# Two-layer hybrid-attention transformer trunk with gated branches and convolutional feed-forward

A Trainium2 kernel in Tile, and a series of changes to it. Each change is traced through the code, then its result is given.

Each layer projects a transposed activation `xT` into three attention mixers, merges them through gates and an output projection, and runs a feed-forward stage with a short convolution in two halves. Most fp32 matmul operands are split into an F32R `hi` and `lo` part, and `mm3` adds three products in PSUM. `Weights` streams chunks in the order of `specs`: a DMA into `rawp`, a split by ScalarE and VectorE, then the matmuls that consume the parts. Attention work waits in the first-in first-out `att.queue`, whose entries pass through `scores`, `turn` and `values` while `gap` slips them between projections. Dependencies on tiles and the limited slots of each tag order the engines, and the PSUM tags `mm`, `pt`, `sc` and `o` use eight banks between them.

## The inputs

The reference program's inputs, by name, type and shape:

~~~text
x: float32 [1, 512, 1024]
rel_table: float32 [32, 32]
w_in: float32 [2, 1024, 8864]
b_gate: float32 [2, 3072]
sinks: float32 [2, 8]
q_norm_g: float32 [2, 256]
kv_norm_g: float32 [2, 128]
w_uq: float32 [2, 256, 768]
w_ukv: float32 [2, 128, 1024]
w_branch: float32 [2, 3, 512, 1024]
w_out: float32 [2, 1024, 1024]
ln1_g: float32 [2, 1024]
ln1_b: float32 [2, 1024]
w_ffn_up: float32 [2, 1024, 5632]
conv_w: float32 [2, 3, 5632]
conv_b: float32 [2, 5632]
w_ffn_down: float32 [2, 2816, 1024]
ln2_g: float32 [2, 1024]
ln2_b: float32 [2, 1024]
~~~

## The kernel

This version passes the check below. Parts that the changes do not touch are left out, as marked.

~~~python
import math
from collections import deque
from contextlib import ExitStack
import numpy as np
import concourse.bass as bass
import concourse.tile as tile
from concourse import mybir
from concourse._compat import with_exitstack
from concourse.masks import make_identity
F32 = mybir.dt.float32
F32R = mybir.dt.float32r
AF = mybir.ActivationFunctionType
ALU = mybir.AluOpType
AX = mybir.AxisListType
DVE = mybir.EngineType.DVE
P = 128
D = 1024
S = 512
KT = D // P
NT = S // P
DEPTH = 2
D_FF = 2816
ALPHA = (2 * DEPTH) ** 0.25
LN_EPS = 1e-5
RMS_EPS = 1e-6
NEG = -1e30
C_SCALE = 96.0 ** -0.5
UNIT = 24 * 0.218
SPAN = 3.5 * UNIT
COL_B = 4608
COL_BKV = COL_B + 512
COL_CQ = COL_BKV + 256
COL_CKV = COL_CQ + 256
COL_G = COL_CKV + 160
TABS = (384, 256, 256, 384)
def dap(base, offset, dims):
    return bass.AP(tensor=base.tensor, offset=base.offset + offset, ap=[list(d) for d in dims])
class Weights:
    AHEAD_LOAD, AHEAD_SPLIT = 4, 2
    def __init__(self, nc, raw_pool, pool, specs):
        self.nc, self.raw_pool, self.pool, self.specs = nc, raw_pool, pool, specs
        self.raw, self.parts = {}, {}
        self.loaded = self.split_to = self.used = 0
    def load(self, upto):
        while self.loaded < min(upto, len(self.specs)):
            raw = self.raw_pool.tile([P, 1024], F32, name="wraw", tag="raw")
            for dst, src in self.specs[self.loaded][2]:
                self.nc.sync.dma_start(dst(raw), src)
            self.raw[self.loaded] = raw
            self.loaded += 1
    def split(self, upto):
        nc = self.nc
        while self.split_to < min(upto, len(self.specs)):
            i = self.split_to
            self.load(i + 1)
            _, n, _, pool = self.specs[i]
            raw = self.raw.pop(i)
            if n == 640:
                hi, lo = (pool.tile([P, 640], F32R, name=nm, tag="cw", bufs=5) for nm in ("whi", "wlo"))
            else:
                tag = "w" if pool is None else "s"
                hi, lo = ((pool or self.pool).tile([P, 1024], F32R, name=nm, tag=tag) for nm in ("whi", "wlo"))
            nc.scalar.activation(hi[:, :n], raw[:, :n], AF.Copy)
            nc.vector.tensor_tensor(lo[:, :n], raw[:, :n], hi[:, :n].bitcast(F32), ALU.subtract)
            self.parts[i] = (hi, lo)
            self.split_to += 1
    def next(self, key, kts, n):
        i = self.used
        assert self.specs[i][0] == key and self.specs[i][1] == kts * n, (self.specs[i], key)
        self.used += 1
        self.split(i + 1)
        self.load(i + 1 + self.AHEAD_LOAD)
        self.split(i + 1 + self.AHEAD_SPLIT)
        return tuple(a[:, :kts * n].rearrange("p (k n) -> p k n", k=kts) for a in self.parts.pop(i))
class Attention:
    def __init__(self):
        self.queue, self.scored, self.turned = deque(), deque(), deque()
        self.budget = 0.0
        self.span, self.end = SPAN, None
    def step(self):
        more = bool(self.queue)
        if self.turned:
            self.turned.popleft().values()
        if len(self.scored) > (1 if more else 0):
            item = self.scored.popleft()
            item.turn()
            self.turned.append(item)
        if more:
            item = self.queue.popleft()
            item.scores()
            self.scored.append(item)
    def items(self):
        return (*self.queue, *self.scored, *self.turned)
    def left(self):
        return sum(i.cost for i in self.queue) + 0.5 * (len(self.scored) + len(self.turned))
    def gap(self, time):
        if self.end is not None:
            self.end -= time
            self.span = max(self.end, UNIT)
        self.budget = min(self.budget + time * self.left() / self.span, 4.0)
        while self.items() and self.budget > 0.0:
            self.budget -= self.queue[0].cost if self.queue else 0.5
            self.step()
    def drain(self, test=lambda item: True):
        while any(test(i) for i in self.items()):
            self.step()
@with_exitstack
def hybrid_trunk(ctx: ExitStack, tc: tile.TileContext, I, out):
    nc = tc.nc
    cp = ctx.enter_context(tc.tile_pool(name="cp", bufs=1))
    xp = ctx.enter_context(tc.tile_pool(name="xp", bufs=1))
    rawp = ctx.enter_context(tc.tile_pool(name="rawp", bufs=4))
    wp = ctx.enter_context(tc.tile_pool(name="wp", bufs=6))
    sp = ctx.enter_context(tc.tile_pool(name="sp", bufs=22))
    tp = ctx.enter_context(tc.tile_pool(name="tp", bufs=2))
    dp = ctx.enter_context(tc.tile_pool(name="dp", bufs=1, space=bass.MemoryType.DRAM))
    ps = ctx.enter_context(tc.tile_pool(name="ps", bufs=1, space=bass.MemoryType.PSUM))
    def bank(tag, bufs, name):
        return ps.tile([P, 512], F32, name=name, tag=tag, bufs=bufs)
    def mm_bank(name):
        return bank("mm", 3, name)
    def pt_bank(name):
        return bank("pt", 2, name)
    def s_bank(name):
        return bank("sc", 2, name)
    def o_bank(name):
        return bank("o", 1, name)
    def four_banks(name, c):
        if c:
            return [mm_bank(name) if t < 3 else o_bank(name) for t in range(NT)]
        return [s_bank(name) if t < 2 else pt_bank(name) for t in range(NT)]
    def slot(name, dtype=F32):
        return sp.tile([P, 1024], dtype, name=name, tag="s")
    def mm3(o, lh, ll, rh, rl, start, stop):
        nc.tensor.matmul(o, lh, rh, start=start, stop=False)
        nc.tensor.matmul(o, lh, rl, start=False, stop=False)
        nc.tensor.matmul(o, ll, rh, start=False, stop=stop)
    def split_to(hi, lo, src, scale=None):
        if scale is None:
            nc.scalar.activation(hi, src, AF.Copy)
            nc.vector.tensor_tensor(lo, src, hi.bitcast(F32), ALU.subtract)
        else:
            nc.scalar.activation(hi, src, AF.Copy, scale=scale)
            nc.vector.scalar_tensor_tensor(lo, src, scale, hi.bitcast(F32), op0=ALU.mult, op1=ALU.subtract)
    specs = []
    def col_chunk(key, w, row0, ncols_w, c0, n, k0=0, kts=KT, pool=None):
        src = dap(w, row0 * ncols_w + k0 * P * ncols_w + c0, [[ncols_w, P], [P * ncols_w, kts], [1, n]])
        specs.append((key, kts * n, [(lambda r: r[:, :kts * n].rearrange("p (k n) -> p k n", k=kts), src)], pool))
    D_IN = I["w_in"].shape[-1]
    N_UP = 2 * D_FF
    KF = D_FF // P
    HALVES = ((0, 11), (11, 22))
    MIXERS = (0, 1, 2)
    GATES = [(i, f) for i in MIXERS for f in range(KT)]
    GATE_LEAD = 2
    A_JOBS = [(hf, g) for hf in range(2) for g in range(3)]
    def plan(l):
        w_in, r_in = I["w_in"], l * D
        def win(key, c0, n, k0=0, kts=KT, pool=None):
            col_chunk((l, key), w_in, r_in, D_IN, c0, n, k0=k0, kts=kts, pool=pool)
        for k in (0, 4):
            win(("cq", k), COL_CQ, 256, k, 4, sp)
        for k in (0, 4):
            win(("ckv", k), COL_CKV, 160, k, 4, tp)
        for j, (hf, g) in enumerate(A_JOBS):
            c0 = g * 1536 + hf * 256
            for k in (0, 4):
                win((j, "v", k), c0 + 1024, 256, k, 4)
            for c in range(2):
                for nm, o in (("q", 0), ("k", 512)):
                    win((j, nm, c), c0 + o + c * P, P)
        win("bk", COL_BKV, P)
        win("bv", COL_BKV + P, P)
        for i in range(4):
            pieces = []
            for kv in range(2):
                src = dap(w_in, r_in * D_IN + COL_B + kv * 256 + i * 64, [[D_IN, P], [P * D_IN, KT], [1, 64]])
                pieces.append((lambda r, o=kv * 64: r.rearrange("p (k n) -> p k n", k=KT)[:, :, o:o + 64], src))
            specs.append(((l, "bq", i), 1024, pieces, None))
        for n in range(len(GATES) + GATE_LEAD):
            if n < len(GATES):
                i, f = GATES[n]
                win(("g", i, f), COL_G + i * D + f * P, P)
            if n >= GATE_LEAD:
                i, f = GATES[n - GATE_LEAD]
                if f % 2 == 0:
                    if i != 1:
                        col_chunk((l, "br", i, f), I["w_branch"], (l * 3 + i) * 512, D, f * P, 256, kts=4)
                        continue
                    pieces = []
                    for h in range(2):
                        src = dap(I["w_branch"], ((l * 3 + i) * 512 + h * 256) * D + f * P,
                                  [[D, 64], [64 * D, 4], [1, 256]])
                        pieces.append((lambda r, o=h * 64: r[o:o + 64].rearrange("p (k n) -> p k n", k=4), src))
                    specs.append(((l, "br", i, f), 1024, pieces, None))
        for c in range(2):
            for k in range(0, KT, 2):
                col_chunk((l, "wo", c, k), I["w_out"], l * D, D, c * 512, 512, k0=k, kts=2, pool=sp if c else None)
        for h0, h1 in HALVES:
            for f in range(h0, h1):
                col_chunk((l, "ug", f), I["w_ffn_up"], l * D, N_UP, f * P, P)
                col_chunk((l, "uv", f), I["w_ffn_up"], l * D, N_UP, D_FF + f * P, P)
            for c in range(2):
                for k in range(h0, h1, 2):
                    col_chunk((l, "dn", c, k), I["w_ffn_down"], l * D_FF, D, c * 512, 512, k0=k,
                              kts=min(2, h1 - k), pool=sp if (h1, c) == (KF, 1) and k >= h1 - 3 else None)
    for l in range(DEPTH):
        plan(l)
    W = Weights(nc, rawp, wp, specs)
    ident = cp.tile([P, P], F32, name="ident")
    make_identity(nc, ident)
    mhalf = cp.tile([P, 2], F32, name="mhalf")
    nc.gpsimd.memset(mhalf, -0.5)
    xin = {}
    for t in range(NT):
        xin[t] = slot(f"xin{t}")
        nc.sync.dma_start(xin[t], I["x"][0, t * P:(t + 1) * P, :])
    W.load(2)
    rope_c = cp.tile([P, NT, 32], F32, name="rope_c")
    rope_s = cp.tile([P, NT, 32], F32, name="rope_s")
    nc.sync.dma_start(rope_c, I["rope_c"].rearrange("(t p) f -> p t f", p=P))
    nc.sync.dma_start(rope_s, I["rope_s"].rearrange("(t p) f -> p t f", p=P))
    cmask = cp.tile([P, 512], F32, name="cmask")
    nc.sync.dma_start(cmask, I["cmask"])
    tabs = []
    rel = cp.tile([33, 32], F32, name="rel")
    nc.vector.memset(rel, NEG)
    nc.sync.dma_start(rel[:32], I["rel_table"])
    hots = [slot("hot"), slot("hot")]
    nc.sync.dma_start(hots[0][:33, :896], I["onehot0"])
    nc.sync.dma_start(hots[1][:33, :384], I["onehot1"])
    def make_tables():
        for g, L in enumerate(TABS):
            c0 = sum(TABS[:g % 3])
            p = mm_bank("pt_tab")
            nc.tensor.matmul(p[:8, :L], rel[:, g * 8:(g + 1) * 8], hots[g // 3][:33, c0:c0 + L], start=True, stop=True)
            ts_ = tp.tile([8, 384], F32, name="tab", tag="w2", bufs=4)
            nc.vector.tensor_copy(ts_[:, :L], p[:8, :L])
            td = dp.tile([8, L], F32, name=f"tabd{g}")
            nc.sync.dma_start(td, ts_[:, :L])
            rep = dp.tile([P, 8 * L], F32, name=f"rep{g}")
            nc.sync.dma_start(rep, dap(td, 0, [[0, P], [1, 8 * L]]))
            tabs.append(rep)
    def load_bias(g, starts):
        L = TABS[g]
        n = 256 if g in (0, 3) else P
        per = 4 // len(starts)
        b = slot("bias")
        v = b[:, :4 * n].rearrange("p (h k) -> p h k", h=4)
        for a, h0 in enumerate(starts):
            nc.sync.dma_start(v[:, a * per:(a + 1) * per],
                                dap(tabs[g], h0 * L + 127, [[8 * L - 1, P], [L, per], [1, n]]))
        return v
    def new_xT():
        return (xp.tile([P, KT, S], F32R, name="xh", tag="xh"), xp.tile([P, KT, S], F32R, name="xl", tag="xl"))
    def put_xT(xT, t, x_tok):
        late = []
        for half in range(2):
            p = pt_bank("xtp")
            for k in range(4):
                nc.tensor.transpose(p[:, k * P:(k + 1) * P], x_tok[:, (half * 4 + k) * P:(half * 4 + k + 1) * P], ident)
            pv = p.rearrange("p (k n) -> p k n", k=4)
            hi, lo = (a[:, half * 4:half * 4 + 4, t * P:(t + 1) * P] for a in xT)
            nc.scalar.activation(hi, pv, AF.Copy)
            late.append((lo, pv, hi))
        def finish():
            for lo, pv, hi in late:
                nc.vector.tensor_tensor(lo, pv, hi.bitcast(F32), ALU.subtract)
        return finish
    xT = new_xT()
    for t in range(NT):
        put_xT(xT, t, xin.pop(t))()
    def o1(o, w, c0, xT, gap, cols=slice(0, S)):
        wh, wl = w
        for k in range(KT):
            mm3(o, wh[:, k, c0:c0 + P], wl[:, k, c0:c0 + P], xT[0][:, k, cols], xT[1][:, k, cols],
                k == 0, k == KT - 1)
            if k == KT // 2 - 1:
                gap(UNIT / 2)
    def rsqrt(r, v, eps):
        nc.gpsimd.tensor_scalar(r, v, eps, None, op0=ALU.add)
        nc.gpsimd.tensor_tensor(r, r, mhalf[:, :r.shape[-1]], ALU.pow)
    def ln_stats(y, st, c):
        nc.vector.bn_stats(st[:, c, :], y[:, c * 512:(c + 1) * 512])
    def ln(y, st, g_bc, b_bc):
        mv = tp.tile([P, 4], F32, name="mv", tag="mv", bufs=4)
        nc.vector.bn_aggr(mv[:, 0:2], st)
        rsqrt(mv[:, 3:4], mv[:, 1:2], LN_EPS)
        nc.vector.scalar_tensor_tensor(y, y, mv[:, 0:1], g_bc, op0=ALU.subtract, op1=ALU.mult)
        nc.vector.scalar_tensor_tensor(y, y, mv[:, 3:4], b_bc, op0=ALU.mult, op1=ALU.add)
    def new_stats(n):
        return [tp.tile([P, 2, 6], F32, name="st", tag="st", bufs=4) for _ in range(n)]
    def bcast(src, off, n, t):
        nc.sync.dma_start(t, dap(src, off, [[0, P], [1, n]]))
    x_dram = None
    for l in range(DEPTH):
        att = Attention()
        gap = att.gap
        vecs = cp.tile([P, 5, 44], F32, name="vecs", tag="vecs", bufs=2)
        bg2 = cp.tile([P, 24], F32, name="bg2", tag="bg2", bufs=2)
        vr = slot("vr")[:44, :640].rearrange("p (a b) -> p a b", a=5)
        nc.gpsimd.memset(vr, 0.0)
        nc.sync.dma_start(vr[:, 0:3, :], I["conv_w"][l].rearrange("w (t f) -> t w f", f=P))
        nc.sync.dma_start(vr[:, 3, :], I["conv_b"][l].rearrange("(t f) -> t f", f=P))
        nc.sync.dma_start(vr[:24, 4, :], I["b_gate"][l].rearrange("(t f) -> t f", f=P))
        def make_vectors():
            p = mm_bank("vecp")
            for i in range(5):
                nc.tensor.transpose(p[:, i * 44:(i + 1) * 44], vr[:, i, :], ident[:44, :44])
            nc.scalar.activation(vecs, p[:, :220].rearrange("p (a b) -> p a b", a=5), AF.Copy)
            nc.scalar.mul(bg2, vecs[:, 4, :24], 0.5)
        qg = cp.tile([P, 384], F32, name="qg", tag="qg")
        bcast(I["q_norm_g"], l * 256, 256, qg[:, :256])
        bcast(I["kv_norm_g"], l * 128, 128, qg[:, 256:])
        sink = cp.tile([P, 2, 8], F32, name="sink", tag="sink")
        bcast(I["sinks"], l * 8, 8, sink[:, 0])
        nc.vector.tensor_scalar(sink[:, 1], sink[:, 0], -1.0, None, op0=ALU.mult)
        wq = [W.next((l, ("cq", k)), 4, 256) for k in (0, 4)]
        wkv = [W.next((l, ("ckv", k)), 4, 160) for k in (0, 4)]
        latT = [sp.tile([P, 2, S], F32R, name="latT", tag="s") for _ in range(3)]
        kr = cp.tile([P, NT, 32], F32, name="kr", tag="kr")
        def rope(dst, src, t, heads):
            c = rope_c[:, t, None, :].to_broadcast([P, heads, 32])
            s_ = rope_s[:, t, None, :].to_broadcast([P, heads, 32])
            r = tp.tile([P, 2, 2, 32], F32, name="rp", tag="rp")[:, :, :heads, :]
            nc.vector.tensor_tensor(r[:, 0], src, c, ALU.mult)
            nc.vector.tensor_tensor(r[:, 1, :, :16], src[:, :, 16:], s_[:, :, :16], ALU.mult)
            nc.vector.tensor_tensor(r[:, 1, :, 16:], src[:, :, :16], s_[:, :, 16:], ALU.mult)
            nc.vector.tensor_tensor(dst, r[:, 0], r[:, 1], ALU.add)
        for t in range(NT):
            p = mm_bank("latp")
            for w, c0, n in ((wq, 0, 256), (wkv, 256, 160)):
                for k in range(KT):
                    mm3(p[:, c0:c0 + n], xT[0][:, k, t * P:(t + 1) * P], xT[1][:, k, t * P:(t + 1) * P],
                        w[k // 4][0][:, k % 4, :], w[k // 4][1][:, k % 4, :], k == 0, k == KT - 1)
            sq = tp.tile([P, 384], F32, name="sq", tag="w2", bufs=4)
            rs = tp.tile([P, 6], F32, name="rs", tag="rs")
            nc.scalar.activation(sq[:, :256], p[:, :256], AF.Square, scale=1.0 / 16.0, accum_out=rs[:, 0:1])
            nc.scalar.activation(sq[:, 256:], p[:, 256:384], AF.Square, scale=128.0 ** -0.5, accum_out=rs[:, 1:2])
            rsqrt(rs[:, 4:6], rs[:, 0:2], RMS_EPS)
            nc.vector.scalar_tensor_tensor(sq[:, :256], p[:, :256], rs[:, 4:5], qg[:, :256], op0=ALU.mult, op1=ALU.mult)
            nc.vector.scalar_tensor_tensor(sq[:, 256:], p[:, 256:384], rs[:, 5:6], qg[:, 256:], op0=ALU.mult, op1=ALU.mult)
            rope(kr[:, t, None, :], p[:, None, 384:416], t, 1)
            q = s_bank("latq")
            for i in range(3):
                nc.tensor.transpose(q[:, i * P:(i + 1) * P], sq[:, i * P:(i + 1) * P], ident)
            for i in range(3):
                split_to(latT[i][:, 0, t * P:(t + 1) * P], latT[i][:, 1, t * P:(t + 1) * P], q[:, i * P:(i + 1) * P])
        o_dram = [dp.tile([S, 512], F32, name=f"o_dram{i}", tag=f"o_dram{i}") for i in range(3)]
        def load_oT(i):
            res = [(slot("oth", F32R).rearrange("p (k n) -> p k n", k=2),
                    slot("otl", F32R).rearrange("p (k n) -> p k n", k=2)) for _ in range(2)]
            for a in range(2):
                od = slot("od").rearrange("p (k n) -> p k n", k=2)
                if i:
                    nc.sync.dma_start(od, dap(o_dram[i], a * 2 * P * S, [[S, P], [P * S, 2], [1, S]]))
                    split_to(*res[a], od)
                    continue
                nc.sync.dma_start(od, dap(o_dram[i], a * 2 * P * 512, [[512, P], [P * 512, 2], [1, 512]]))
                for t in range(2):
                    p = pt_bank("otp")
# ... lines 362 to 368 left out
        class Item:
            def __init__(self, job, t):
                self.job, self.t = job, t
                self.cost, self.mixer = job.cost(t), job.mixer
            def scores(self):
# ... lines 374 to 376 left out
                self.sb = tp.tile([P, 512], F32, name="sb", tag="sb", bufs=4) if nk <= 2 else slot("sb")
# ... lines 378 to 396 left out
            def turn(self):
                nt = 2 * len(self.job.keys(self.t))
                self.job.normalize(self, nt // 2 * P)
                self.p = []
                for a0 in range(0, nt, 4):
                    m = min(4, nt - a0)
                    p = pt_bank("ptp")
                    for a in range(a0, a0 + m):
                        nc.tensor.transpose(p[:, (a - a0) * P:(a - a0 + 1) * P], self.sb[:, a * P:(a + 1) * P], ident)
                    q = slot("pT", F32R).rearrange("p (a n) -> p a n", a=2)
                    split_to(q[:, 0, :m * P], q[:, 1, :m * P], p[:, :m * P])
                    self.p.append(q)
            def values(self):
# ... lines 410 to 413 left out
                for h in range(2):
                    for a, kt in enumerate(keys):
                        q, c = self.p[(h * nk + a) // 4], (h * nk + a) % 4 * P
                        (ph, pl), v = (q[:, i, c:c + P] for i in range(2)), j.vv[kt // j.vt][:, kt % j.vt, j.vh + h]
                        if j.direct:
                            mm3(o[:64, h * P:(h + 1) * P], v[:, 0], v[:, 1], ph, pl, a == 0, a == nk - 1)
                        else:
                            v = v.rearrange("p a d -> p (a d)")
                            nc.tensor.matmul(o[:, h * P:(h + 1) * P], ph, v, start=a == 0, stop=False)
                            nc.tensor.matmul(o[:, h * P:(h + 1) * P], pl, v, start=False, stop=a == nk - 1)
                if j.direct:
                    ot = tp.tile([P, 2, P], F32, name="ot", tag="ot", bufs=3)[:64]
                    nc.scalar.activation(ot, o[:64, :2 * P].rearrange("p (h n) -> p h n", h=2), AF.Copy)
                    nc.gpsimd.dma_start(dap(o_dram[j.mixer], j.c * P * S + t * P, [[S, 64], [64 * S, 2], [1, P]]), ot)
                else:
                    j.finish(t, self, o)
        def halves(h, q, k, qs, ks):
            b = slice(h * 64, h * 64 + 64)
            return q[b, 0, qs], q[b, 1, qs], k[b, 0, ks], k[b, 1, ks]
        def block_diagonal(src):
            parts = []
            for nm in ("kh", "kl"):
                a = slot(nm, F32R).rearrange("p (h n) -> p h n", h=2)
                nc.gpsimd.memset(a[64:, 0, :].bitcast(F32), 0.0)
                nc.gpsimd.memset(a[:64, 1, :].bitcast(F32), 0.0)
                parts.append(a)
            for h in range(2):
                b = slice(h * 64, h * 64 + 64)
                hi, lo = (a[b, h, :].rearrange("p (r i) -> p r i", r=4) for a in parts)
                split_to(hi, lo, src[b])
            return parts
        class JobA:
            scale, mixer, direct = 1.0, 0, False
            def __init__(self, hf, g, c, bv, vv):
                self.hf, self.g, self.c, self.bv, self.vv = hf, g, c, bv, vv
                self.joint = g > 0
                self.vt, self.vh = 2, 2 * c
            def normalize(self, item, n):
                pass
            def keys(self, t):
                return ([t - 1, t] if t else [t]) if self.g == 0 else [t]
            def cost(self, t):
                return 0.4 + 0.3 * len(self.keys(t))
            def stats(self, t, item):
                item.row = tp.tile([P, 132], F32, name="row", tag="row", bufs=4)
                return item.row[:, P:]
            def qk(self, h, qs, ks):
                return halves(h, self.q, self.k, qs, ks)
            def qk_joint(self, qs, ks):
                return self.q[:, 0, qs], self.q[:, 1, qs], self.k[0][:, :, ks], self.k[1][:, :, ks]
            def bias(self, h, nk):
                v = self.bv[:, 2 * self.c + h, :]
                return v if nk == 2 or self.g else v[:, P:]
            def floor(self, h):
                return 3.0e38
            def finish(self, t, item, o):
                nc.vector.tensor_reduce(item.row[:, :P].rearrange("p (h d) -> p h d", h=2),
                                        o[:, :2 * P].rearrange("p (h a d) -> p h d a", h=2, a=2), axis=AX.X, op=ALU.add)
                first, step = (t * P, 1) if self.g == 0 else (t, 4)
                nc.gpsimd.dma_start(dap(arow[self.hf], (self.g * S + first) * 264 + self.c * 132,
                                        [[step * 264, P], [1, 132]]), item.row)
        def project_a(l, j):
# ... lines 476 to 478 left out
            def tok(a, k, t):
                return a[:, k, t::4] if g else a[:, k, t * P:(t + 1) * P]
            w = [W.next((l, (j, "v", k)), 4, 256) for k in (0, 4)]
            for t in range(NT):
# ... lines 483 to 485 left out
                if t % 2:
                    v = vv[t // 2].rearrange("p t h a d -> p (t h) a d")
                    split_to(v[:, :, 0, :], v[:, :, 1, :], pv[t // 2].rearrange("p t (h d) -> p (t h) d", h=4))
                gap(UNIT / 2)
            if not tabs:
                make_tables()
            if j == 0:
                make_vectors()
            bv = load_bias(g, (hf * 4,))
            for c in range(2):
                job = JobA(hf, g, c, bv, vv)
                for nm in ("q", "k"):
                    w = W.next((l, (j, nm, c)), KT, P)
                    p = mm_bank("qkp")
                    o1(p, w, 0, xT, gap)
                    if g and nm == "k":
                        job.k = block_diagonal(p.rearrange("p (i r) -> p r i", r=4))
                        gap(UNIT / 2)
                        continue
                    r = slot(nm, F32R).rearrange("p (a n) -> p a n", a=2)
                    setattr(job, nm, r)
                    src, dh, dl = p[:, :], r[:, 0, :], r[:, 1, :]
                    if g:
                        src = src.rearrange("p (i r) -> p r i", r=4)
                        dh, dl = (a.rearrange("p (r i) -> p r i", r=4) for a in (dh, dl))
                    split_to(dh, dl, src, 0.125 if nm == "q" else None)
                    gap(UNIT / 2)
                att.queue.extend(Item(job, t) for t in range(NT))
            if g == 2:
                att.queue.extend(Combine(hf, t) for t in range(NT))
        class JobB(JobA):
            g, mixer, joint, direct, vt, vh = 0, 1, False, True, NT, 0
            def __init__(self, i, bv, kv):
                self.i = self.c = i
                self.bv = bv
                self.k, self.vv = kv
            def stats(self, t, item):
                return tp.tile([P, 4], F32, name="bst", tag="bst", bufs=6)
            def bias(self, h, nk):
                v = self.bv[:, 2 * h + self.i % 2, :]
                return v if nk == 2 else v[:, P:]
            def floor(self, h):
                hd = 4 * h + self.i
                return sink[:, 1, hd:hd + 1]
            def normalize(self, item, n):
                st = item.st
                sm = tp.tile([P, 2], F32, name="sm", tag="sm")
                nc.vector.tensor_tensor(sm, sink[:, 0, self.i::4], st[:, 0:2], ALU.add)
                nc.scalar.activation(sm, sm, AF.Exp)
                nc.vector.tensor_tensor(st[:, 2:4], st[:, 2:4], sm, ALU.add)
                scale_rows(item, n)
            def project(self, l):
                p = mm_bank("qkp")
                o1(p, W.next((l, "bq", self.i), KT, P), 0, xT, gap)
                self.q = slot("q", F32R).rearrange("p (a n) -> p a n", a=2)
                split_to(self.q[:, 0, :], self.q[:, 1, :], p[:, :], 0.125)
                gap(UNIT / 2)
        def scale_rows(item, n):
            st = item.st
            nc.vector.reciprocal(st[:, 0:2], st[:, 2:4])
            for h in range(2):
                v = item.sb[:, h * n:(h + 1) * n]
                nc.vector.tensor_scalar(v, v, st[:, h:h + 1], None, op0=ALU.mult)
        def project_bkv(l):
            w = W.next((l, "bk"), KT, P)
            kk = slot("bk", F32R).rearrange("p (a n) -> p a n", a=2)
            vv = slot("bv", F32R).rearrange("p (t h a d) -> p t h a d", t=4, h=2, a=2)
            p = mm_bank("qkp")
            o1(p, w, 0, xT, gap)
            split_to(kk[:, 0, :], kk[:, 1, :], p[:, :])
            gap(UNIT / 2)
            p = mm_bank("vp")
            o1(p, W.next((l, "bv"), KT, P), 0, xT, gap)
            v_T = tp.tile([P, S], F32, name="v_T", tag="w2", bufs=4)
            nc.scalar.activation(v_T, p, AF.Copy)
            gap(UNIT / 2)
            p = pt_bank("vtp")
            for t in range(NT):
                nc.tensor.transpose(p[:, t * P:(t + 1) * P], v_T[:, t * P:(t + 1) * P], ident)
            v = vv.rearrange("p t h a d -> p (t h) a d")
            split_to(v[:, :, 0, :], v[:, :, 1, :], p.rearrange("p (t d) -> p t d", d=64))
            return kk, [vv]
        class JobC:
            scale, mixer, joint, direct, vt, vh = C_SCALE, 2, False, True, NT, 0
            def __init__(self, c):
                self.c = c
                self.q = {}
            def normalize(self, item, n):
                scale_rows(item, n)
            def keys(self, t):
                return list(range(t + 1))
            def cost(self, t):
                return 0.4 + 0.3 * len(self.keys(t))
            def stats(self, t, item):
                return tp.tile([P, 4], F32, name="bst", tag="bst", bufs=6)
            def qk(self, h, qs, ks):
                q = self.q[qs.start // P]
                return q[:96, 0, h, :], q[:96, 1, h, :], self.kh[:96, h, ks], self.kl[:96, h, ks]
            def bias(self, h, nk):
                return cmask[:, 512 - nk * P:]
            def floor(self, h):
                return 3.0e38
            def load(self, l):
                raw = tp.tile([P, 640], F32, name="craw", tag="cw", bufs=5)
                nc.sync.dma_start(raw[:, :384].rearrange("p (k n) -> p k n", k=2),
                                  dap(I["w_uq"], l * 256 * 768 + self.c * 192, [[768, P], [P * 768, 2], [1, 192]]))
                nc.sync.dma_start(raw[:, 384:640], dap(I["w_ukv"], l * 128 * 1024 + self.c * 256, [[1024, P], [1, 256]]))
                self.w = tuple(tp.tile([P, 640], F32R, name=n, tag="cw", bufs=5) for n in ("cwh", "cwl"))
                split_to(self.w[0][:, :640], self.w[1][:, :640], raw[:, :640])
        class ProjectC:
            cost, mixer = 0.6, 2
            def __init__(self, l, job, t):
                self.l, self.job, self.t = l, job, t
            def scores(self):
# ... lines 600 to 611 left out
                self.qk = qk = tp.tile([P, 2, 2, 96], F32, name="cqk", tag="w2", bufs=4)
# ... lines 613 to 619 left out
            def turn(self):
                j, t = self.job, self.t
                ts_ = slice(t * P, (t + 1) * P)
                z = pt_bank("cz")
                for i in range(2):
                    for h in range(2):
                        nc.tensor.transpose(z[:96, (2 * i + h) * P:(2 * i + h + 1) * P], self.qk[:, i, h, :], ident)
                zv = z[:96].rearrange("p (h n) -> p h n", h=4)
                q = j.q[t] = tp.tile([P, 2, 2, P], F32R, name="cq", tag="cq", bufs=2)
                split_to(q[:96, 0], q[:96, 1], zv[:, 0:2])
                split_to(j.kh[:96, :, ts_], j.kl[:96, :, ts_], zv[:, 2:4])
            def values(self):
                if self.t == 1 and self.job.c < 3:
                    jobs_c[self.job.c + 1].load(self.l)
        arow = [dp.tile([3, S, 264], F32, name=f"arow{h}", tag=f"arow{h}") for h in range(2)]
        class Combine:
            cost, mixer = 0.6, 0
            def __init__(self, hf, t):
                self.hf, self.t = hf, t
            def scores(self):
                pass
            def turn(self):
                self.ct = sp.tile([P, 3, 264], F32, name="ct", tag="s")
                nc.sync.dma_start(self.ct, dap(arow[self.hf], self.t * P * 264, [[264, P], [S * 264, 3], [1, 264]]))
            def values(self):
                ct = self.ct.rearrange("p g (r n) -> p g r n", r=2)
                nm, lv = (ct[:, :, :, c:c + 2].rearrange("p g r h -> p (g r) h") for c in (P, P + 2))
                mx = tp.tile([P, 2, 4], F32, name="cmx", tag="cmx")
                def over_groups(z):
                    return z.rearrange("p (g a) h -> p a h g", g=3)
                def each_group(z):
                    return z.rearrange("p (a h) -> p a h", a=2)[:, None].to_broadcast([P, 3, 2, 2])
                w = tp.tile([P, 2, 6, 2], F32, name="cw_", tag="cw_")
                wg = w[:, 0].rearrange("p (g a) h -> p g a h", g=3)
                nc.vector.tensor_reduce(mx[:, 0].rearrange("p (a h) -> p a h", a=2), over_groups(nm), axis=AX.X, op=ALU.min)
                nc.vector.tensor_tensor(wg, each_group(mx[:, 0]), nm.rearrange("p (g a) h -> p g a h", g=3), ALU.subtract)
                nc.scalar.activation(w[:, 0], w[:, 0], AF.Exp)
                nc.vector.tensor_tensor(w[:, 1], w[:, 0], lv, ALU.mult)
                nc.vector.tensor_reduce(mx[:, 1].rearrange("p (a h) -> p a h", a=2), over_groups(w[:, 1]), axis=AX.X, op=ALU.add)
                nc.vector.reciprocal(mx[:, 0], mx[:, 1])
                nc.vector.tensor_tensor(wg, wg, each_group(mx[:, 0]), ALU.mult)
                ov = ct[:, :, :, :P].rearrange("p g r n -> p (g r) n").rearrange("p a (h d) -> p a h d", h=2)
                nc.vector.tensor_tensor(ov, ov, w[:, 0][:, :, :, None].to_broadcast([P, 6, 2, 64]), ALU.mult)
                ot = tp.tile([P, 256], F32, name="ot", tag="ot", bufs=3)
                o2 = ot.rearrange("p (r n) -> p r n", r=2)
                nc.vector.tensor_tensor(o2, ct[:, 0, :, :P], ct[:, 1, :, :P], ALU.add)
                nc.vector.tensor_tensor(o2, o2, ct[:, 2, :, :P], ALU.add)
                nc.gpsimd.dma_start(o_dram[0][self.t * P:(self.t + 1) * P, self.hf * 256:(self.hf + 1) * 256], ot)
        jobs_c = [JobC(c) for c in range(4)]
        for j in range(len(A_JOBS)):
            project_a(l, j)
        kv = project_bkv(l)
        for i in range(4):
            if i % 2 == 0:
                bv = load_bias(3, (i, 4 + i))
            job = JobB(i, bv, kv)
            job.project(l)
            att.queue.extend(Item(job, t) for t in range(NT))
        jobs_c[0].load(l)
        for job in jobs_c:
            pc, items = ([cls(*a, job, t) for t in range(NT)] for cls, a in ((ProjectC, (l,)), (Item, ())))
            att.queue.extend((pc[0], pc[1], items[0], pc[2], items[1], pc[3], items[2], items[3]))
        att.end = 20 * UNIT
        mg = [slot(f"mg{a}").rearrange("p (f n) -> p f n", f=2) for a in range(4)]
        mhl, oT, gs = [], {}, {}
        for n in range(len(GATES) + GATE_LEAD):
            if n < len(GATES):
# ... lines 687 to 689 left out
                gs[n] = tp.tile([P, S], F32, name="gs", tag="w2", bufs=4)
# ... lines 691 to 725 left out
        def out_proj(p, t, w, k):
            for kk in range(2):
                hi, lo = (a[:, kk, t * P:(t + 1) * P] for a in mhl[k // 2])
                mm3(p, hi, lo, w[0][:, kk, :], w[1][:, kk, :], k + kk == 0, k + kk == KT - 1)
        def residual(t, c, p):
            cs = slice(c * 512, (c + 1) * 512)
            nc.vector.scalar_tensor_tensor(x1[t][:, cs], x1[t][:, cs], ALPHA, p, op0=ALU.mult, op1=ALU.add)
            ln_stats(x1[t], st[t], c)
# ... lines 734 to 758 left out
        def conv(p, ft, name):
            c = tp.tile([P, S], F32, name=name, tag="w2", bufs=4)
            w = [vecs[:, i, ft:ft + 1] for i in range(4)]
            nc.scalar.activation(c, p, AF.Identity, scale=w[2], bias=w[3])
            nc.vector.scalar_tensor_tensor(c[:, 1:], p[:, :S - 1], w[1], c[:, 1:], op0=ALU.mult, op1=ALU.add)
            nc.vector.scalar_tensor_tensor(c[:, 2:], p[:, :S - 2], w[0], c[:, 2:], op0=ALU.mult, op1=ALU.add)
            return c
        if l + 1 < DEPTH:
            x_dram = dp.tile([S, D], F32, name="x_dram")
        for hi_, (h0, h1) in enumerate(HALVES):
            hT = {}
            def glu(f, cg, cv):
                nc.scalar.activation(cg, cg, AF.Silu)
                nc.vector.tensor_tensor(cv, cv, cg, ALU.mult)
                hT[f] = sp.tile([P, 2, S], F32R, name="hT", tag="s")
                split_to(hT[f][:, 0, :], hT[f][:, 1, :], cv)
            def pair(f):
                return (("ug", f), ("uv", KF + f))
# ... lines 777 to 794 left out
            def down(p, t, w, k):
                for kk in range(k, min(k + 2, h1)):
                    h = hT[kk]
                    mm3(p, h[:, 0, t * P:(t + 1) * P], h[:, 1, t * P:(t + 1) * P], w[0][:, kk - k, :], w[1][:, kk - k, :],
                        kk == h0, kk == h1 - 1)
# ... lines 800 to 838 left out
_INS = ['x', 'rel_table', 'w_in', 'b_gate', 'sinks', 'q_norm_g', 'kv_norm_g', 'w_uq', 'w_ukv', 'w_branch', 'w_out',
        'ln1_g', 'ln1_b', 'w_ffn_up', 'conv_w', 'conv_b', 'w_ffn_down', 'ln2_g', 'ln2_b']
def _bucket(n):
    n = np.maximum(n, 0)
    scaled = np.log(np.maximum(n, 1).astype(np.float32) / 16) / math.log(2048 / 16)
    large = 16 + (scaled * 16).astype(np.int32)
    return np.where(n < 16, n, np.minimum(large, 31))
# ... lines 846 to 868 left out
def kernel(**inputs):
# ... lines 870 to 873 left out
    for name, a in list((n, inputs[n]) for n in _INS) + list(_constants().items()):
        a = np.ascontiguousarray(a)
        arrays[f"in_{name}_dram"] = a
        args[name] = nc.dram_tensor(f"in_{name}_dram", a.shape, mybir.dt.from_np(a.dtype), kind="ExternalInput").ap()
    o = nc.dram_tensor("out_0_dram", (1, S, D), F32, kind="ExternalOutput").ap()
# ... lines 879 to 883 left out
~~~

## The check

Each version is built for the chip and then run in the instruction-level simulator with its race detector on. The run must end, and the outputs must be finite and agree with the reference within bounds. A version can fail by a data race (a PSUM bank conflict among them), a semaphore race, a deadlock, NaN or inf, wrong values, a read of memory that it has not written, or a refusal by the build. The simulator fills memory that was never written with NaN and refuses most reads of bytes that still belong to an earlier tile. Tile gives a tile its slot at its first write; tiles of one tag take their slots in the order in which the code first writes them, while other ready work may be reordered; a deadlock over slots is found when the kernel is built.

## Change 1, to the kernel above

~~~diff
--- before.py
+++ after.py
@@ -55,11 +55,8 @@
             self.load(i + 1)
             _, n, _, pool = self.specs[i]
             raw = self.raw.pop(i)
-            if n == 640:
-                hi, lo = (pool.tile([P, 640], F32R, name=nm, tag="cw", bufs=5) for nm in ("whi", "wlo"))
-            else:
-                tag = "w" if pool is None else "s"
-                hi, lo = ((pool or self.pool).tile([P, 1024], F32R, name=nm, tag=tag) for nm in ("whi", "wlo"))
+            tag = "w" if pool is None else "s"
+            hi, lo = ((pool or self.pool).tile([P, 1024], F32R, name=nm, tag=tag) for nm in ("whi", "wlo"))
             nc.scalar.activation(hi[:, :n], raw[:, :n], AF.Copy)
             nc.vector.tensor_tensor(lo[:, :n], raw[:, :n], hi[:, :n].bitcast(F32), ALU.subtract)
             self.parts[i] = (hi, lo)
@@ -153,15 +150,13 @@
     MIXERS = (0, 1, 2)
     GATES = [(i, f) for i in MIXERS for f in range(KT)]
     GATE_LEAD = 2
-    A_JOBS = [(hf, g) for hf in range(2) for g in range(3)]
+    A_JOBS = [(0, 0), (0, 1), (0, 2), (1, 1), (1, 2), (1, 0)]
     def plan(l):
         w_in, r_in = I["w_in"], l * D
         def win(key, c0, n, k0=0, kts=KT, pool=None):
             col_chunk((l, key), w_in, r_in, D_IN, c0, n, k0=k0, kts=kts, pool=pool)
-        for k in (0, 4):
-            win(("cq", k), COL_CQ, 256, k, 4, sp)
-        for k in (0, 4):
-            win(("ckv", k), COL_CKV, 160, k, 4, tp)
+        for k in range(0, KT, 2):
+            win(("lat", k), COL_CQ, 416, k, 2, sp if k < (4 if l else 0) else None)
         for j, (hf, g) in enumerate(A_JOBS):
             c0 = g * 1536 + hf * 256
             for k in (0, 4):
@@ -215,7 +210,8 @@
     for t in range(NT):
         xin[t] = slot(f"xin{t}")
         nc.sync.dma_start(xin[t], I["x"][0, t * P:(t + 1) * P, :])
-    W.load(2)
+        if t == 0:
+            W.load(4)
     rope_c = cp.tile([P, NT, 32], F32, name="rope_c")
     rope_s = cp.tile([P, NT, 32], F32, name="rope_s")
     nc.sync.dma_start(rope_c, I["rope_c"].rearrange("(t p) f -> p t f", p=P))
@@ -232,7 +228,7 @@
     def make_tables():
         for g, L in enumerate(TABS):
             c0 = sum(TABS[:g % 3])
-            p = mm_bank("pt_tab")
+            p = s_bank("pt_tab")
             nc.tensor.matmul(p[:8, :L], rel[:, g * 8:(g + 1) * 8], hots[g // 3][:33, c0:c0 + L], start=True, stop=True)
             ts_ = tp.tile([8, 384], F32, name="tab", tag="w2", bufs=4)
             nc.vector.tensor_copy(ts_[:, :L], p[:8, :L])
@@ -268,8 +264,7 @@
                 nc.vector.tensor_tensor(lo, pv, hi.bitcast(F32), ALU.subtract)
         return finish
     xT = new_xT()
-    for t in range(NT):
-        put_xT(xT, t, xin.pop(t))()
+    put_xT(xT, 0, xin.pop(0))()
     def o1(o, w, c0, xT, gap, cols=slice(0, S)):
         wh, wl = w
         for k in range(KT):
@@ -304,7 +299,7 @@
         nc.sync.dma_start(vr[:, 3, :], I["conv_b"][l].rearrange("(t f) -> t f", f=P))
         nc.sync.dma_start(vr[:24, 4, :], I["b_gate"][l].rearrange("(t f) -> t f", f=P))
         def make_vectors():
-            p = mm_bank("vecp")
+            p = pt_bank("vecp")
             for i in range(5):
                 nc.tensor.transpose(p[:, i * 44:(i + 1) * 44], vr[:, i, :], ident[:44, :44])
             nc.scalar.activation(vecs, p[:, :220].rearrange("p (a b) -> p a b", a=5), AF.Copy)
@@ -315,8 +310,7 @@
         sink = cp.tile([P, 2, 8], F32, name="sink", tag="sink")
         bcast(I["sinks"], l * 8, 8, sink[:, 0])
         nc.vector.tensor_scalar(sink[:, 1], sink[:, 0], -1.0, None, op0=ALU.mult)
-        wq = [W.next((l, ("cq", k)), 4, 256) for k in (0, 4)]
-        wkv = [W.next((l, ("ckv", k)), 4, 160) for k in (0, 4)]
+        wl = [W.next((l, ("lat", k)), 2, 416) for k in range(0, KT, 2)]
         latT = [sp.tile([P, 2, S], F32R, name="latT", tag="s") for _ in range(3)]
         kr = cp.tile([P, NT, 32], F32, name="kr", tag="kr")
         def rope(dst, src, t, heads):
@@ -328,11 +322,12 @@
             nc.vector.tensor_tensor(r[:, 1, :, 16:], src[:, :, :16], s_[:, :, 16:], ALU.mult)
             nc.vector.tensor_tensor(dst, r[:, 0], r[:, 1], ALU.add)
         for t in range(NT):
+            if t + 1 in xin:
+                put_xT(xT, t + 1, xin.pop(t + 1))()
             p = mm_bank("latp")
-            for w, c0, n in ((wq, 0, 256), (wkv, 256, 160)):
-                for k in range(KT):
-                    mm3(p[:, c0:c0 + n], xT[0][:, k, t * P:(t + 1) * P], xT[1][:, k, t * P:(t + 1) * P],
-                        w[k // 4][0][:, k % 4, :], w[k // 4][1][:, k % 4, :], k == 0, k == KT - 1)
+            for k in range(KT):
+                mm3(p[:, :416], xT[0][:, k, t * P:(t + 1) * P], xT[1][:, k, t * P:(t + 1) * P],
+                    wl[k // 2][0][:, k % 2, :], wl[k // 2][1][:, k % 2, :], k == 0, k == KT - 1)
             sq = tp.tile([P, 384], F32, name="sq", tag="w2", bufs=4)
             rs = tp.tile([P, 6], F32, name="rs", tag="rs")
             nc.scalar.activation(sq[:, :256], p[:, :256], AF.Square, scale=1.0 / 16.0, accum_out=rs[:, 0:1])
@@ -511,7 +506,7 @@
                     split_to(dh, dl, src, 0.125 if nm == "q" else None)
                     gap(UNIT / 2)
                 att.queue.extend(Item(job, t) for t in range(NT))
-            if g == 2:
+            if j % 3 == 2:
                 att.queue.extend(Combine(hf, t) for t in range(NT))
         class JobB(JobA):
             g, mixer, joint, direct, vt, vh = 0, 1, False, True, NT, 0
~~~

The change repacks the latent weights as four 416-column `lat` chunks, all from `wp` in layer 0, moves `put_xT` calls into the latent loop, reorders `A_JOBS`, and reassigns two PSUM banks. Two things are to be checked: whether every `Combine` is queued behind all three groups of its half, and whether the `w` slots hold all `lat` parts that layer 0 keeps live together.

`plan` and the calls `project_a(l, j)` both walk `A_JOBS`, so j = 0 to 2 belong to half 0 and j = 3 to 5 to half 1. `if j % 3 == 2:` is true at j = 2 and j = 5, once the items of that half's third group are queued. `step` takes entries in order and calls `values()` on the entry ahead before `turn()`, so the stores to `arow[hf]` precede the loads of `Combine`. That place holds.

In layer 0 `k < (4 if l else 0)` is never true, so four chunks put eight `hi` and `lo` tiles on tag `w`, which has `bufs=6`. Chunks 0 to 2 fill the six slots, and the `hi` of chunk 3 waits. Chunk 0 is released only after the t = 3 matmuls read `wl[0]`. Those write a fourth `latp`, but `mm_bank` has three slots, held by t = 0, 1 and 2. None of these is complete without its matmuls at k = 6 and 7, which read `wl[3]`, the chunk that waits. The circle is closed.

Verdict: it deadlocks.

Result: the version deadlocked.

~~~text
DeadlockException: Deadlock detected!
Tile whi_159 (needed by I-161, InstActivation from kernel.py::60) is waiting for a slot of tag 'w' of pool 'wp' (bufs=6); all of that tag's slots are held by whi_143, whi_149, whi_153, wlo_144, wlo_150, wlo_154.
Tile qg_9847 (needed by I-9848, InstDMACopy from kernel.py::289) is waiting for a slot of tag 'qg' (without tag= or offset=, a tile's tag is its name) of pool 'cp' (bufs=1); all of that tag's slots are held by qg_137.
Tile sink_9850 (needed by I-9851, InstDMACopy from kernel.py::289) is waiting for a slot of tag 'sink' (without tag= or offset=, a tile's tag is its name) of pool 'cp' (bufs=1); all of that tag's slots are held by sink_140.
[cut]
~~~

## Change 2, to the kernel above

~~~diff
--- before.py
+++ after.py
@@ -153,7 +153,7 @@
     MIXERS = (0, 1, 2)
     GATES = [(i, f) for i in MIXERS for f in range(KT)]
     GATE_LEAD = 2
-    A_JOBS = [(hf, g) for hf in range(2) for g in range(3)]
+    A_JOBS = [(0, 0), (0, 1), (0, 2), (1, 1), (1, 2), (1, 0)]
     def plan(l):
         w_in, r_in = I["w_in"], l * D
         def win(key, c0, n, k0=0, kts=KT, pool=None):
~~~

The change reorders `A_JOBS` so that the second half projects groups 1 and 2 before group 0, and leaves the rest of the kernel as it was. Two things are to be checked: whether all three groups' rows of `arow[1]` are written before `Combine` loads them into `ct`, and whether `plan` lists the weight chunks in the order in which `project_a` calls `W.next`.

`finish` stores each `JobA` item's rows into its own group of `arow[self.hf]`, and `Combine.turn` loads all three groups through the dimension `[S * 264, 3]`. For half 1, `if g == 2:` is true at the pair (1, 2), which is j = 4. The four `Combine` entries therefore join `att.queue` before `project_a(l, 5)` appends the items of (1, 0).

`step` uses `popleft`, so these loads come in program order before every `finish` of group 0 in half 1, and there is no earlier write of that group for them to wait on. In layer 0 nothing else writes that group. The first load takes 128 × 3 × 264 elements, and the 128 × 264 of group 0, one third, are still the NaN fill.

`plan` keys its chunks with j from `enumerate(A_JOBS)` and takes `c0` from the same pair. `project_a` asks for `(j, "v", k)`, then `q` and `k` for each c, in the listed order, so that place holds. Unwritten rows still reach `ct`.

Verdict: it produces NaN or inf.

Result: the version produced NaN or inf.

~~~text
NonfiniteError: arow1_513 has 33792 nan elements, 33.33333333333333%
~~~

## Change 3, to the kernel above

~~~diff
--- before.py
+++ after.py
@@ -36,7 +36,7 @@
 def dap(base, offset, dims):
     return bass.AP(tensor=base.tensor, offset=base.offset + offset, ap=[list(d) for d in dims])
 class Weights:
-    AHEAD_LOAD, AHEAD_SPLIT = 4, 2
+    AHEAD_LOAD, AHEAD_SPLIT = 4, 1
     def __init__(self, nc, raw_pool, pool, specs):
         self.nc, self.raw_pool, self.pool, self.specs = nc, raw_pool, pool, specs
         self.raw, self.parts = {}, {}
@@ -422,9 +422,9 @@
                             nc.tensor.matmul(o[:, h * P:(h + 1) * P], ph, v, start=a == 0, stop=False)
                             nc.tensor.matmul(o[:, h * P:(h + 1) * P], pl, v, start=False, stop=a == nk - 1)
                 if j.direct:
-                    ot = tp.tile([P, 2, P], F32, name="ot", tag="ot", bufs=3)[:64]
-                    nc.scalar.activation(ot, o[:64, :2 * P].rearrange("p (h n) -> p h n", h=2), AF.Copy)
-                    nc.gpsimd.dma_start(dap(o_dram[j.mixer], j.c * P * S + t * P, [[S, 64], [64 * S, 2], [1, P]]), ot)
+                    ot = tp.tile([P, P], F32, name="otd", tag="otd")
+                    nc.scalar.activation(ot, o[:, :P], AF.Copy)
+                    nc.gpsimd.dma_start(dap(o_dram[j.mixer], j.c * P * S + t * P, [[S, P], [1, P]]), ot)
                 else:
                     j.finish(t, self, o)
         def halves(h, q, k, qs, ks):
@@ -660,7 +660,7 @@
                 nc.vector.tensor_tensor(wg, wg, each_group(mx[:, 0]), ALU.mult)
                 ov = ct[:, :, :, :P].rearrange("p g r n -> p (g r) n").rearrange("p a (h d) -> p a h d", h=2)
                 nc.vector.tensor_tensor(ov, ov, w[:, 0][:, :, :, None].to_broadcast([P, 6, 2, 64]), ALU.mult)
-                ot = tp.tile([P, 256], F32, name="ot", tag="ot", bufs=3)
+                ot = tp.tile([P, 256], F32, name="ot", tag="ot")
                 o2 = ot.rearrange("p (r n) -> p r n", r=2)
                 nc.vector.tensor_tensor(o2, ct[:, 0, :, :P], ct[:, 1, :, :P], ALU.add)
                 nc.vector.tensor_tensor(o2, o2, ct[:, 2, :, :P], ALU.add)
~~~

The change lowers `AHEAD_SPLIT` to one, copies direct attention outputs as one 128-by-128 block through a new `otd` tile, and gives `ot` the pool's default buffer count. Two things are to be checked: whether the matmuls in `values` leave both heads' results in `o[:, :P]`, and whether each weight chunk is still split before its matmuls read it.

For a direct job, `mm3(o[:64, h * P:(h + 1) * P], ...)` puts head 0 on partitions 0 to 63, columns 0 to 127, and head 1 on the same partitions, columns 128 to 255. The new copy reads `o[:, :P]`, which is 128 partitions of columns 0 to 127. No matmul of this tile writes partitions 64 to 127.

Before the first `JobB` item the queue takes in 6 × 2 × 4 = 48 `JobA` items. They run the same `values`, and their branch writes `o[:, h * P:(h + 1) * P]` on all 128 partitions. The upper half that the activation into `otd` reads thus still belongs to an earlier `o`. A chip would also be wrong: head 1's rows of `o_dram` would take stale numbers, and columns 128 to 255 would never be stored.

In `next`, `self.split(i + 1)` runs before the parts are returned, and `split` itself calls `self.load(i + 1)`. A lower `AHEAD_SPLIT` shortens the lead and leaves that order as it is, so the weight chunks hold. The copy of `o` does not.

Verdict: it reads memory that it has not written, or goes out of bounds.

Result: the version read memory that it had not written, or went out of bounds.

~~~text
RuntimeError: Attempt to read data for psum tensor op_3759 (id: 232) accessed memory that's potentially conflicting with
  - op_3562 (line 119, id: 222)
~~~

## Change 4, to the kernel above

~~~diff
--- before.py
+++ after.py
@@ -55,11 +55,8 @@
             self.load(i + 1)
             _, n, _, pool = self.specs[i]
             raw = self.raw.pop(i)
-            if n == 640:
-                hi, lo = (pool.tile([P, 640], F32R, name=nm, tag="cw", bufs=5) for nm in ("whi", "wlo"))
-            else:
-                tag = "w" if pool is None else "s"
-                hi, lo = ((pool or self.pool).tile([P, 1024], F32R, name=nm, tag=tag) for nm in ("whi", "wlo"))
+            tag = "w" if pool is None else "s"
+            hi, lo = ((pool or self.pool).tile([P, 1024], F32R, name=nm, tag=tag) for nm in ("whi", "wlo"))
             nc.scalar.activation(hi[:, :n], raw[:, :n], AF.Copy)
             nc.vector.tensor_tensor(lo[:, :n], raw[:, :n], hi[:, :n].bitcast(F32), ALU.subtract)
             self.parts[i] = (hi, lo)
@@ -153,15 +150,13 @@
     MIXERS = (0, 1, 2)
     GATES = [(i, f) for i in MIXERS for f in range(KT)]
     GATE_LEAD = 2
-    A_JOBS = [(hf, g) for hf in range(2) for g in range(3)]
+    A_JOBS = [(0, 0), (0, 1), (0, 2), (1, 1), (1, 2), (1, 0)]
     def plan(l):
         w_in, r_in = I["w_in"], l * D
         def win(key, c0, n, k0=0, kts=KT, pool=None):
             col_chunk((l, key), w_in, r_in, D_IN, c0, n, k0=k0, kts=kts, pool=pool)
-        for k in (0, 4):
-            win(("cq", k), COL_CQ, 256, k, 4, sp)
-        for k in (0, 4):
-            win(("ckv", k), COL_CKV, 160, k, 4, tp)
+        for k in range(0, KT, 2):
+            win(("lat", k), COL_CQ, 416, k, 2, sp if k < (4 if l else 2) else None)
         for j, (hf, g) in enumerate(A_JOBS):
             c0 = g * 1536 + hf * 256
             for k in (0, 4):
@@ -215,7 +210,8 @@
     for t in range(NT):
         xin[t] = slot(f"xin{t}")
         nc.sync.dma_start(xin[t], I["x"][0, t * P:(t + 1) * P, :])
-    W.load(2)
+        if t == 0:
+            W.load(4)
     rope_c = cp.tile([P, NT, 32], F32, name="rope_c")
     rope_s = cp.tile([P, NT, 32], F32, name="rope_s")
     nc.sync.dma_start(rope_c, I["rope_c"].rearrange("(t p) f -> p t f", p=P))
@@ -232,7 +228,7 @@
     def make_tables():
         for g, L in enumerate(TABS):
             c0 = sum(TABS[:g % 3])
-            p = mm_bank("pt_tab")
+            p = s_bank("pt_tab")
             nc.tensor.matmul(p[:8, :L], rel[:, g * 8:(g + 1) * 8], hots[g // 3][:33, c0:c0 + L], start=True, stop=True)
             ts_ = tp.tile([8, 384], F32, name="tab", tag="w2", bufs=4)
             nc.vector.tensor_copy(ts_[:, :L], p[:8, :L])
@@ -268,8 +264,7 @@
                 nc.vector.tensor_tensor(lo, pv, hi.bitcast(F32), ALU.subtract)
         return finish
     xT = new_xT()
-    for t in range(NT):
-        put_xT(xT, t, xin.pop(t))()
+    put_xT(xT, 0, xin.pop(0))()
     def o1(o, w, c0, xT, gap, cols=slice(0, S)):
         wh, wl = w
         for k in range(KT):
@@ -304,7 +299,7 @@
         nc.sync.dma_start(vr[:, 3, :], I["conv_b"][l].rearrange("(t f) -> t f", f=P))
         nc.sync.dma_start(vr[:24, 4, :], I["b_gate"][l].rearrange("(t f) -> t f", f=P))
         def make_vectors():
-            p = mm_bank("vecp")
+            p = pt_bank("vecp")
             for i in range(5):
                 nc.tensor.transpose(p[:, i * 44:(i + 1) * 44], vr[:, i, :], ident[:44, :44])
             nc.scalar.activation(vecs, p[:, :220].rearrange("p (a b) -> p a b", a=5), AF.Copy)
@@ -315,8 +310,7 @@
         sink = cp.tile([P, 2, 8], F32, name="sink", tag="sink")
         bcast(I["sinks"], l * 8, 8, sink[:, 0])
         nc.vector.tensor_scalar(sink[:, 1], sink[:, 0], -1.0, None, op0=ALU.mult)
-        wq = [W.next((l, ("cq", k)), 4, 256) for k in (0, 4)]
-        wkv = [W.next((l, ("ckv", k)), 4, 160) for k in (0, 4)]
+        wl = [W.next((l, ("lat", k)), 2, 416) for k in range(0, KT, 2)]
         latT = [sp.tile([P, 2, S], F32R, name="latT", tag="s") for _ in range(3)]
         kr = cp.tile([P, NT, 32], F32, name="kr", tag="kr")
         def rope(dst, src, t, heads):
@@ -328,11 +322,12 @@
             nc.vector.tensor_tensor(r[:, 1, :, 16:], src[:, :, :16], s_[:, :, 16:], ALU.mult)
             nc.vector.tensor_tensor(dst, r[:, 0], r[:, 1], ALU.add)
         for t in range(NT):
+            if t + 1 in xin:
+                put_xT(xT, t + 1, xin.pop(t + 1))()
             p = mm_bank("latp")
-            for w, c0, n in ((wq, 0, 256), (wkv, 256, 160)):
-                for k in range(KT):
-                    mm3(p[:, c0:c0 + n], xT[0][:, k, t * P:(t + 1) * P], xT[1][:, k, t * P:(t + 1) * P],
-                        w[k // 4][0][:, k % 4, :], w[k // 4][1][:, k % 4, :], k == 0, k == KT - 1)
+            for k in range(KT):
+                mm3(p[:, :416], xT[0][:, k, t * P:(t + 1) * P], xT[1][:, k, t * P:(t + 1) * P],
+                    wl[k // 2][0][:, k % 2, :], wl[k // 2][1][:, k % 2, :], k == 0, k == KT - 1)
             sq = tp.tile([P, 384], F32, name="sq", tag="w2", bufs=4)
             rs = tp.tile([P, 6], F32, name="rs", tag="rs")
             nc.scalar.activation(sq[:, :256], p[:, :256], AF.Square, scale=1.0 / 16.0, accum_out=rs[:, 0:1])
@@ -511,7 +506,7 @@
                     split_to(dh, dl, src, 0.125 if nm == "q" else None)
                     gap(UNIT / 2)
                 att.queue.extend(Item(job, t) for t in range(NT))
-            if g == 2:
+            if j % 3 == 2:
                 att.queue.extend(Combine(hf, t) for t in range(NT))
         class JobB(JobA):
             g, mixer, joint, direct, vt, vh = 0, 1, False, True, NT, 0
~~~

The change repacks the latent weights as four 416-column `lat` chunks, one from `sp` in layer 0 and two in layer 1, interleaves `put_xT` with the latent loop, and reorders `A_JOBS`. Two things are to be checked: whether the `w` and `s` slots hold all `lat` parts live together, and whether each `Combine` is queued behind all three groups of its half.

In layer 0 `k < 2` sends one chunk to tag `s` and three to tag `w`: six `hi` and `lo` tiles for `bufs=6`. The `s` tiles first written up to `latT` are four `xin`, two `hots`, `vr`, two `lat` parts and three `latT`, which is 12 of 22. All four chunks can therefore be live together. The chunks that `AHEAD_SPLIT` prepares next wait for a `w` slot, but no latent matmul reads them, so the loop reaches t = 3 and releases the six.

In layer 1 two chunks use four `w` slots and two use four `s` slots. Older `w` tiles hold weight chunks of layer 0, whose matmuls read no `lat` part, so their release does not depend on these chunks. The demand on `s` is that of the kernel above, whose two `cq` chunks take four `s` slots at the same place in the order.

`if j % 3 == 2:` is true at j = 2, the pair (0, 2), and at j = 5, the pair (1, 0). Each is the third job of its half and has just queued its items. `step` calls `values()` on the entry ahead before it calls `turn()`, so all three groups are stored before `Combine` loads them.

Verdict: it passes the check.

Result: the version passed the check.

## Change 5, to the kernel above

~~~diff
--- before.py
+++ after.py
@@ -422,9 +422,9 @@
                             nc.tensor.matmul(o[:, h * P:(h + 1) * P], ph, v, start=a == 0, stop=False)
                             nc.tensor.matmul(o[:, h * P:(h + 1) * P], pl, v, start=False, stop=a == nk - 1)
                 if j.direct:
-                    ot = tp.tile([P, 2, P], F32, name="ot", tag="ot", bufs=3)[:64]
-                    nc.scalar.activation(ot, o[:64, :2 * P].rearrange("p (h n) -> p h n", h=2), AF.Copy)
-                    nc.gpsimd.dma_start(dap(o_dram[j.mixer], j.c * P * S + t * P, [[S, 64], [64 * S, 2], [1, P]]), ot)
+                    ot = tp.tile([P, P], F32, name="otd", tag="otd")
+                    nc.scalar.activation(ot, o[:, :P], AF.Copy)
+                    nc.gpsimd.dma_start(dap(o_dram[j.mixer], j.c * P * S + t * P, [[S, P], [1, P]]), ot)
                 else:
                     j.finish(t, self, o)
         def halves(h, q, k, qs, ks):
@@ -555,15 +555,14 @@
             split_to(kk[:, 0, :], kk[:, 1, :], p[:, :])
             gap(UNIT / 2)
             p = mm_bank("vp")
-            o1(p, W.next((l, "bv"), KT, P), 0, xT, gap)
-            v_T = tp.tile([P, S], F32, name="v_T", tag="w2", bufs=4)
-            nc.scalar.activation(v_T, p, AF.Copy)
-            gap(UNIT / 2)
-            p = pt_bank("vtp")
+            w = W.next((l, "bv"), KT, P)
             for t in range(NT):
-                nc.tensor.transpose(p[:, t * P:(t + 1) * P], v_T[:, t * P:(t + 1) * P], ident)
+                for k in range(KT):
+                    mm3(p[:, t * P:(t + 1) * P], xT[0][:, k, t * P:(t + 1) * P], xT[1][:, k, t * P:(t + 1) * P],
+                        w[0][:, k, :], w[1][:, k, :], k == 0, k == KT - 1)
             v = vv.rearrange("p t h a d -> p (t h) a d")
             split_to(v[:, :, 0, :], v[:, :, 1, :], p.rearrange("p (t d) -> p t d", d=64))
+            gap(UNIT)
             return kk, [vv]
         class JobC:
             scale, mixer, joint, direct, vt, vh = C_SCALE, 2, False, True, NT, 0
@@ -660,7 +659,7 @@
                 nc.vector.tensor_tensor(wg, wg, each_group(mx[:, 0]), ALU.mult)
                 ov = ct[:, :, :, :P].rearrange("p g r n -> p (g r) n").rearrange("p a (h d) -> p a h d", h=2)
                 nc.vector.tensor_tensor(ov, ov, w[:, 0][:, :, :, None].to_broadcast([P, 6, 2, 64]), ALU.mult)
-                ot = tp.tile([P, 256], F32, name="ot", tag="ot", bufs=3)
+                ot = tp.tile([P, 256], F32, name="ot", tag="ot")
                 o2 = ot.rearrange("p (r n) -> p r n", r=2)
                 nc.vector.tensor_tensor(o2, ct[:, 0, :, :P], ct[:, 1, :, :P], ALU.add)
                 nc.vector.tensor_tensor(o2, o2, ct[:, 2, :, :P], ALU.add)
~~~

The change stores direct attention outputs as one 128-by-128 block through `otd`, computes the `bv` projection token-major without transposes, and drops the explicit `bufs` of `ot`. Two things are to be checked: whether the new `bv` matmuls leave `p` in the layout that the split into `vv` expects, and whether `o[:, :P]` holds both heads' results when it is copied.

In the new `bv` loop the stationary operand is `xT[0][:, k, t * P:(t + 1) * P]` and the moving one is `w[0][:, k, :]`, so the result has tokens on partitions and the 128 value columns of block t at `t * P`. Reading `p` with d=64 gives eight groups in the order (t, h), which is the order of `"p t h a d -> p (t h) a d"`. Each block finishes k = 7 before the next starts, and by the Trainium skill's page on PSUM a starting matmul clears written-bits and not data. This place holds.

For a direct job the two heads' matmuls write `o[:64, h * P:(h + 1) * P]`, which is partitions 0 to 63 of columns 0 to 255. The copy into `otd` reads `o[:, :P]`, including partitions 64 to 127, which this tile never writes. Ahead of the first `JobB` item, 48 `JobA` items went through the same `values` and wrote all 128 partitions, so those bytes belong to an earlier `o`. On a chip, head 1's rows in `o_dram` would be stale as well.

Verdict: it reads memory that it has not written, or goes out of bounds.

Result: the version read memory that it had not written, or went out of bounds.

~~~text
RuntimeError: Attempt to read data for psum tensor op_3828 (id: 231) accessed memory that's potentially conflicting with
  - op_3631 (line 119, id: 221)
~~~
